# A change to a kernel

A Trainium2 kernel in raw Bass. Each change is traced through the code before it is run; then its result is given, and at the end why.

## The inputs

From the reference program:

~~~python
D_MODEL = 1024
BATCH = 1
SEQ = 256
DEPTH = 2
GROUP_WIDTH = D_MODEL // 4
HEAD_DIM = 64
N_HEADS_GROUP = GROUP_WIDTH // HEAD_DIM
D_MIX = 4 * GROUP_WIDTH
MOBA_BLOCK = 256
MOBA_TOPK = 3
MOBA_Q_CHUNK = 32
MLA_Q_RANK = 192
MLA_KV_RANK = 128
MLA_NOPE = 64
MLA_ROPE = 32
MLA_V = HEAD_DIM
MLA_QK = MLA_NOPE + MLA_ROPE
SB_Q_BLOCK = 128
SSM_HEADDIM = 64
SSM_HEADS = GROUP_WIDTH // SSM_HEADDIM
SSM_GROUPS = 2
SSM_STATE = 64
SSM_CONV = 4
SSM_CHUNK = 128
SSM_XBC = GROUP_WIDTH + 2 * SSM_GROUPS * SSM_STATE
D_FF = 2816
FFN_CONV = 3
ROPE_THETA = 10000.0
ATTN_Q_BLOCK = 128
EPS = 1e-6
MOBA_COLS = 3 * GROUP_WIDTH
MLA_COLS = MLA_Q_RANK + MLA_KV_RANK + MLA_ROPE
SB_COLS = 3 * GROUP_WIDTH
SSM_COLS = GROUP_WIDTH + SSM_XBC + SSM_HEADS
IN_COLS = MOBA_COLS + MLA_COLS + SB_COLS + SSM_COLS
CHUNK = 64
N_META = 16
META_PAD = CHUNK - N_META
A_HEADS = 8
IDX_HEADS = 8
IDX_DIM = 64
DSA_MAX_K = 256
A_QBLK = 64
B_HEADS = 8
B_VDIM = 2 * HEAD_DIM
C_HEADS = 8
C_KV_HEADS = 2
def setup_inputs(seed=0):
    out = dict(first_inputs(seed))
    for name, value in second_inputs(seed + 1).items():
        if name != "x":
            out[name + "_2"] = value
    return out
def setup_inputs(seed=0):
    import zlib
    import numpy as np
    out = dict(_drawn_inputs(seed))
    spreads = {}
    factors = {'ssm_conv_b': 3.555,
     'ffn_conv_b': 2.813,
     'ffn1_norm_2': 3.292,
     'ffn2_norm_2': 3.893,
     'ev_a_q_norm_2': 8.0,
     'ev_a_k_norm_2': 8.0,
     'od_c_q_norm_2': 8.0,
     'od_c_k_norm_2': 8.0,
     'od_c_sinks_2': 8.0,
     'od_d_scale_2': 4.419}
    for name, (base, spread) in spreads.items():
        noise = np.random.default_rng([zlib.crc32(name.encode()), seed]).standard_normal(out[name].shape)
        drawn = base * np.exp(spread * noise) if base else spread * noise
        out[name] = __import__('jax').numpy.asarray(drawn.astype(out[name].dtype))
    for name, factor in factors.items():
        out[name] = (out[name] * factor).astype(out[name].dtype)
    return out
~~~

## The kernel

This version passes the check below. Parts that the changes do not touch are left out, as marked.

~~~python
from collections import namedtuple
from contextlib import ExitStack
import numpy as np
import concourse.bass as bass
from concourse import mybir
F32 = mybir.dt.float32
F32R = mybir.dt.float32r
I32 = mybir.dt.int32
ALU = mybir.AluOpType
ACT = mybir.ActivationFunctionType
AX = mybir.AxisListType
P = 128
D = 1024
KD = D // P
SEQ = 256
META = 16
TT = SEQ + META
DEPTH = 2
FF = 2816
KF = FF // P
NSPLIT = KF + KD
WIN, WOUT = KD * 2 * P, KF * P
HD = 64
TOPK = min(256, SEQ // 4)
# ... lines 25 to 29 left out
RETAINED = [(0, 128), (128, 128), (256, META)]
# ... lines 31 to 37 left out
SIGNALS = '''
# ... lines 39 to 45 left out
    v_ready v_zero kr_ready qk_ready pv_done pv_copied
    sm_qk sm_nb sm_exp sm_p sm_pt sm_ptc
# ... lines 48 to 54 stand in the diff
    def ffn(f):
        nonlocal split
        for j in range(NSPLIT):
            split += 1
# ... lines 59 to 81 left out
    return out
EARLY = (0, 1, 5)
# ... lines 84 to 94 stand in the diff
def columns(widths):
    at, out = 0, {}
# ... lines 97 to 106 left out
CC = columns([("ident", 128), ("ones", 128), ("blk", 128), ("rot", 128), ("rot_mla", 128), ("later", 128),
# ... lines 108 to 153 left out
    for kt, (t0, tl) in enumerate(RETAINED):
# ... lines 155 to 162 left out
    for qt, (t0, tl) in enumerate(KEYS3):
# ... lines 164 to 167 left out
def build_program(nc, wmix, wfi, wfo, wmla, params, consts, masks, xin, positions, out):
    chunks = plan_chunks()
    mix_at = {}
    at = 0
    for source, width, _ in chunks:
        if source[0] == "mix":
            mix_at[source[1]] = at
            at += P * width
    out_at = at
    with ExitStack() as ctx:
# ... lines 178 to 183 stand in the diff
        con = sb("con", [P, CC["end"]])
        mask = sb("mask", [P, 3, TT])
        rstd = sb("rstd", [P, TT])
# ... lines 187 to 193 stand in the diff
                return ffn_ctx.enter_context(nc.sbuf_tensor(name, shape, dt))
            split = sbf("split", [P, 4, WOUT])
            whi, wlo = [split[:, i, :] for i in range(2)], [split[:, 2 + i, :] for i in range(2)]
            Hhi, Hlo = sbf("Hhi", [P, KD, TT]), sbf("Hlo", [P, KD, TT])
            hidhi, hidlo = sbf("hidhi", [P, KF, TT]), sbf("hidlo", [P, KF, TT])
        more = sb("more", [P, 4 * WOUT])
        G = sb("G", [P, 8, TT])
        HP = G
        wm = sb("wm", [P, WM])
        H = sb("H", [P, KD, TT])
        early_at = [t[:].rearrange("p k t -> p (k t)")[:, 0:WIN] for t in (H, G)]
# ... lines 205 to 210 stand in the diff
        IQ, IK = PT[:, 0, :, :], PT[:, 1, 0, :]
        posi = PT[:, 0, 0, 0:SEQ].bitcast(I32)
# ... lines 213 to 217 left out
        cols = small[:, 29:45]
# ... lines 219 to 231 left out
        lane_a = Lane(0, (W0, W1, W2), QK, VP, PT, PB, negmax, rowsum, sinkex)
        wc = (spare(PT_AT + 8 * SEQ, [4, SEQ]), spare(PT_AT + 12 * SEQ, [4, SEQ]), PT[:, 2, :, :])
        lane_mb = Lane(12, wc, QK, VP, PT, PB, negmax, rowsum, None)
        lane_ml = Lane(4, wb, spare(QK_AT, [8, TT]), vb, spare(PT_AT, [2, 4, SEQ]), spare(PB_AT, [4, TT]), small[:, 1:5],
# ... lines 236 to 241 stand in the diff
            place += 4 * (TT - t0)
        lane_b2 = Lane(4, wb, spare(QK_AT, [8, TT]), spare(QK_AT + 8 * TT, [3, 8, P]), ret_pt, None, None, None, None)
        lane_b3 = Lane(4, wb, QK, VP, spare(PT_AT, [3, 4, TT]), spare(PB_AT, [4, TT]), small[:, 1:5], small[:, 5:9],
                       small[:, 9:13])
        SBQ = MIX[:, 8:12, 0:SEQ]
# ... lines 247 to 263 left out
        S = Signals(*[ctx.enter_context(nc.semaphore(n)) for n in SIGNALS.split()])
        def C(name, width, rows=P):
# ... lines 266 to 268 left out
        ident, ones, blk = C("ident", P), C("ones", P), C("blk", P)
        def wat(slot, n, w):
            return wa[:, slot, 0:n * w].rearrange("p (k c) -> p k c", k=n)
        WA = (S.wa0, S.wa1)
# ... lines 273 to 282 left out
        def norm_plan(lane, T, n, src, dst, ms=None, gains=None, rows=P, width=P, one=None, groups=None, rot=None,
                      post=None, scaled=False, sig=shared, tall=None):
            src = lane.at + src if isinstance(src, int) else src
            ms = src if ms is None else lane.at + ms
            groups = tuple(range(n)) if groups is None else groups
            widths = width if isinstance(width, tuple) else (width,)
            return NormPlan(lane, T, n, src, ms, dst, gains, rows, widths, ones if one is None else one, groups, rot,
                            post, scaled, sig, tall or (rows,) * n)
        def per_head(a, n):
            return a.unsqueeze(1).to_broadcast([a.shape[0], n, a.shape[1]])
        def moba_qk(l):
            return norm_plan(lane_mb, SEQ, 4, 0, QK[:, 0:4, 0:SEQ], gains=[A(f"mobaq{l}")] * 2 + [A(f"mobak{l}")] * 2,
                             width=HD, one=blk, rot=rope64, sig=of_moba)
# ... lines 296 to 303 left out
        def mla_qk(l, k):
            return norm_plan((lane_ml, lane_mk)[k], SEQ, 4, 0, lane_ml.QK[0:96, 4 * k:4 * k + 4, 0:SEQ],
                             gains=[A(f"mlak{l}" if k else f"mlaq{l}", 0, 96)] * 4, rows=96, width=96, rot=rope_mla, sig=of_mla)
        def ssm_out(l):
            return norm_plan(lane_ss, SEQ, 2, wb[2][:, 0:2, 0:SEQ], MIX[:, 6:8, 0:SEQ], ms=0,
                             gains=[A(f"ssmg{l}", i) for i in range(2)], width=256, groups=(0, 0), sig=of_ssm)
# ... lines 310 to 316 stand in the diff
            return qk[HD * (h % 2):HD * (h % 2) + HD, t, :]
        def soft1():
# ... lines 319 to 348 left out
        def chunk_counter():
            taken = [0]
            def take(n=1):
                taken[0] += n
                return taken[0] - n
# ... lines 354 to 356 left out
        def _(sp):
            sp.dma_start(X[:, :, META:TT], xin[:, 0:KD * SEQ].rearrange("p (k t) -> p k t", k=KD)).then_inc(S.x_in, 16)
            sp.dma_start(par[:], params).then_inc(S.par_in, 16)
            take = chunk_counter()
# ... lines 361 to 364 left out
            def load_mix(n):
                for _ in range(n):
                    c = take()
                    source, width, _done = chunks[c]
                    slot_free(c)
                    src = wmix[mix_at[source[1]]:mix_at[source[1]] + P * width].rearrange("(p w) -> p w", p=P)
                    sp.dma_start(wa[:, c % 2, 0:width], src).then_inc(WA[c % 2], 16)
            def load_early(f, j):
                sp.dma_start(early_at[j], wfi[f * KF + j]).then_inc(EARLY_IN[j], 16)
            def load_ffn(f):
                early = 2 if f in EARLY else 0
                c = take(NSPLIT - early) - early
                for j in range(early, early + 2):
                    slot_free(c + j)
                    sp.dma_start(wa[:, (c + j) % 2, 0:WIN], wfi[f * KF + j]).then_inc(WA[(c + j) % 2], 16)
                with sp.Fori(0, (KF - 2 - early) // 4) as i:
                    for r in range(4):
                        slot = (c + r) % 2
                        sp.wait_ge(S.w_lo, 4 * i + (NSPLIT * f + early + r + 1))
                        sp.dma_start(wa[:, slot, 0:WIN], wfi[bass.ds(i * 4 + (f * KF + 2 + early + r), 1)].rearrange(
                            "o p w -> (o p) w")).then_inc(WA[slot], 16)
                for j in range(KF - early, KF):
                    slot_free(c + j)
                    sp.dma_start(wa[:, (c + j) % 2, 0:WIN], wfi[f * KF + j]).then_inc(WA[(c + j) % 2], 16)
                for m in range(KD):
                    slot_free(c + KF + m)
                    sp.dma_start(wa[:, (c + m) % 2, 0:WOUT], wfo[f * KD + m]).then_inc(WA[(c + m) % 2], 16)
# ... lines 392 to 397 left out
            sp.dma_start(wa[:, 0, 0:MIX1[0] // 2], first[:, 0:MIX1[0] // 2]).then_inc(S.w_first, 16)
            sp.dma_start(wa[:, 0, MIX1[0] // 2:MIX1[0]], first[:, MIX1[0] // 2:MIX1[0]]).then_inc(WA[0], 16)
# ... lines 400 to 421 left out
            width = 12 * 256
# ... lines 423 to 442 left out
        def _(pe):
            upto, take = counter(), chunk_counter()
            acts, xs, ffns, norms = [4], [0], [0], [0]
            def landed(c):
                pe.wait_ge(WA[c % 2], 16 * (c // 2 + 1))
# ... lines 448 to 472 left out
            def tiles(w, cuts, T, src=None, kt=KD, rows=P):
                src = H if src is None else src
                for c0, m, place in cuts:
                    for k in range(kt):
                        if k == 4 and second_half[0] is not None:
                            pe.wait_ge(S.h_ready, second_half[0])
                            second_half[0] = None
                        mm = pe.matmul(places[T][0:m, place, 0:T], w[0:rows, k, c0:c0 + m], src[0:rows, k, 0:T],
                                       start=k == 0, stop=k == kt - 1)
                return mm
            def tokens(w, c0, n, toks, spots, src=None, kt=KD):
                src = H if src is None else src
                for (t0, tl), (bank, at) in zip(toks, spots):
                    for k in range(kt):
                        mm = pe.matmul(PS[0:tl, bank, at:at + n], src[:, k, t0:t0 + tl], w[:, k, c0:c0 + n],
                                       start=k == 0, stop=k == kt - 1)
                return mm
            def use(c, base, n, w):
                assert take() == base + c
                return wat(landed(base + c), n, w)
            def mean_square(q):
                ps, W = places[q.T], q.lane.W
                pe.wait_ge(q.sig.sq, upto(q.sig.sq))
                for i, g in enumerate(q.groups):
                    mm = pe.matmul(ps[0:q.rows, q.ms + g, 0:q.T], q.one[0:q.tall[i], 0:q.rows], W[1][0:q.tall[i], i, 0:q.T],
                                   start=g not in q.groups[:i], stop=g not in q.groups[i + 1:])
                mm.then_inc(q.sig.ms, 1)
                upto(q.sig.rs)
# ... lines 501 to 532 left out
            def mixer1(l):
# ... lines 534 to 648 left out
                for kt in range(2):
                    for n in range(2):
                        c0 = (2 * kt + n) * P
# ... lines 652 to 657 left out
                for kt in range(2):
                    for g in range(2):
                        lo, c0 = HD * g, 256 * kt
# ... lines 661 to 665 left out
                wo = [use(6, base, KD, P * PER1)]
# ... lines 667 to 694 left out
            def attend_scores(a, qt):
# ... lines 696 to 700 left out
                for i, (q, k) in enumerate(a.heads):
# ... lines 702 to 704 left out
                    if i == 1:
                        meta(0)
                        meta(1).then_inc(S.sm_even, 1)
                pe.wait_ge(S.sm_even, upto(S.sm_even))
# ... lines 709 to 728 left out
            def even():
# ... lines 730 to 733 left out
                dsa = [sparse_plan(g) for g in range(2)]
                jobs, visits = [0], [0]
                def fill(name, w=None):
                    f = jobs[0]
                    assert FILL[f][0] == name
# ... lines 739 to 753 stand in the diff
                    if v:
                        pe.wait_ge(S.ix_relu, upto(S.ix_relu))
# ... lines 756 to 767 left out
                def token_parts(w, kt, bank):
                    t0, tl = KEYS3[kt]
                    for j in range(KD):
                        mm = pe.matmul(PS[0:tl, bank, :], H[:, j, t0:t0 + tl], w[:, j, :], start=j == 0, stop=j == 7)
                        if j == 7:
                            mm.then_inc(S.dv_in, 1)
                        if j % 2:
                            yield
                def decay_scores(g, kt):
                    t0, tl = RETAINED[kt]
                    if kt:
                        pe.wait_ge(S.rt_m, upto(S.rt_m))
                    for j in range(4):
                        h = 4 * g + j
                        mm = pe.matmul(PS[0:tl, at + j, 0:TT - t0], half(4 + h // 2, h, lane.QK)[:, t0:t0 + tl],
                                       half(h // 2, h, lane.QK)[:, t0:TT], start=True, stop=True)
                    mm.then_inc(S.rt_s, 1)
                def retained(g):
                    pe.wait_ge(S.rt_m, upto(S.rt_m))
                    for j in range(4):
                        for kt, (t0, tl) in enumerate(RETAINED):
                            mm = pe.matmul(PS[:, at + j, t0:TT], lane.VP[0:tl, kt, 4 * g + j, :], lane.PT[kt][0:tl, j, :],
                                           start=kt == 0, stop=kt == 2)
                    mm.then_inc(S.rt_pv, 1)
                from_gained(use(0, base, KD, 512), [(P * i, P, i) for i in range(4)], TT, 6).then_inc(S.prod_done, 1)
                normed_input()
                w = use(1, base, KD, 136)
                tiles(w, [(0, P, 4)], TT)
                tokens(w, P, 8, KEYS3, [(5, 0), (5, 8), (5, 16)]).then_inc(S.prod_done, 1)
# ... lines 797 to 808 left out
                for _ in token_parts(wv, 1, 3):
                    logits()
                pe.wait_ge(S.dv_out, 1)
                tokens(wv, 0, 512, KEYS3[2:], [(2, 0)]).then_inc(S.dv_in, 1)
# ... lines 813 to 821 stand in the diff
                for a in dsa:
                    attend_scores(a, 0)
# ... lines 824 to 834 stand in the diff
                    attend_transposes(a, 1)
                fill("rk", w)
# ... lines 837 to 890 stand in the diff
                pe.wait_ge(S.nr_done, upto(S.nr_done))
                for m in range(KD):
                    if m == 4:
                        pe.wait_ge(S.out2_in, 16)
                        wo.append(VP_out)
                    if m == 6:
                        pe.wait_ge(S.out3_in, 16)
# ... lines 898 to 902 left out
            def odd():
# ... lines 904 to 907 left out
                def stream(i):
                    if i >= 2:
                        pe.wait_ge(S.dx_out, i - 1)
                    mm = tiles(wd, [(P * (3 - i), P, 6 + i % 2)], TT)
                    mm.then_inc(S.dx_tile, 1) if i < 3 else mm.then_inc(S.prod_done, 1)
                def window_project(m, ks, first, last):
                    w = wo[m // PER_ODD]
                    for j in ks:
                        c0 = P * (m % PER_ODD)
# ... lines 917 to 920 left out
                from_gained(use(0, base, KD, 512), [(P * i, P, i) for i in range(4)], TT, 6).then_inc(S.prod_done, 1)
# ... lines 922 to 924 left out
                tokens(w, 256, P, KEYS3, [(7, 0), (7, P), (7, 2 * P)]).then_inc(S.prod_done, 1)
# ... lines 926 to 947 left out
                pe.wait_ge(S.pool_y, upto(S.pool_y))
# ... lines 949 to 951 left out
                wo = [use(4, base, KD, P * PER_ODD)]
# ... lines 953 to 955 left out
                pe.wait_ge(S.mix_ready, upto(S.mix_ready))
# ... lines 957 to 968 left out
            def product3(o, hi, lo, xhi, xlo, first, last):
                pe.matmul(o, hi, xhi, start=first, stop=False)
                pe.matmul(o, hi, xlo, start=False, stop=False)
                return pe.matmul(o, lo, xhi, start=False, stop=last)
            def ffn(T, plain=True):
# ... lines 974 to 976 left out
                def pair(i, r, new=False, xhi=Hhi, xlo=Hlo, group=1):
# ... lines 978 to 981 left out
                    hi, lo = (w[r % 2][:, 0:WIN].rearrange("p (k c) -> p k c", k=KD) for w in (whi, wlo))
# ... lines 983 to 1008 left out
                with pe.Fori(0, 2) as i:
                    for r in range(4):
                        pe.wait_ge(S.w_lo, 4 * i + (n + KF + r + 1))
                        pe.wait_ge(S.x_tile, 4 * i + (xs[0] - 4 + r + 1)) if xs[0] >= 4 else None
                        hi, lo = (w[r % 2][:, 0:WOUT].rearrange("p (k c) -> p k c", k=KF) for w in (whi, wlo))
# ... lines 1014 to 1033 left out
        def _(act):
            upto, take = counter(), chunk_counter()
# ... lines 1036 to 1041 left out
            def use_exp_and_ln():
                act.preload_act_table_set("natural_log_exp_and_others")
# ... lines 1044 to 1053 left out
            def round_chunk(c, n, width, i=0):
                slot = c % 2
# ... lines 1056 to 1096 left out
            def soft_exp(a, qt):
                q0, ql = a.tiles[qt]
                pb, keys = a.lane.PB, q0 + ql
# ... lines 1100 to 1112 left out
            def mixer1(l):
# ... lines 1114 to 1137 left out
                act.copy(SBQ, places[SEQ][:, 0:4, :]).then_inc(S.qk_ready, 1)
# ... lines 1139 to 1150 left out
                act.copy(ZS[:, :, 0:SEQ], places[SEQ][:, 12:14, :]).then_inc(S.z_out, 1)
# ... lines 1152 to 1154 left out
                act.activation(ZS[:, :, 0:SEQ], ZS[:, :, 0:SEQ], ACT.Silu).then_inc(S.ssm_xc, 1)
# ... lines 1156 to 1192 left out
            def attend_exp(a, qt):
                ql, keys = KEYS3[qt][1], sum(KEYS3[qt])
# ... lines 1195 to 1209 left out
            def even():
# ... lines 1211 to 1213 left out
                dsa = [sparse_plan(g) for g in range(2)]
                jobs, visits = [0], [0]
                def filled_tile(name):
                    f = jobs[0]
# ... lines 1218 to 1229 stand in the diff
                    jobs[0] += 1
                def relu():
# ... lines 1232 to 1234 left out
                    if v >= 2:
                        act.wait_ge(S.ix_acc, v - 1)
# ... lines 1237 to 1242 stand in the diff
                    relu()
                product(base + 2)
                squares_of(q)
                for _ in range(4):
                    relu()
# ... lines 1248 to 1296 stand in the diff
            def odd():
                base = take(4)
                q, k = qk2(lane_a, "odq", 4, 0, True), qk2(lane_b3, "odk", 2, 4)
                swa = [window_plan(g) for g in range(2)]
                def stream(i):
                    act.wait_ge(S.dx_tile, i + 1) if i < 3 else product(base + 2)
                    act.copy(DX[:, 3 - i, :], PS[:, 6 + i % 2, 0:TT]).then_inc(S.dx_out, 1)
# ... lines 1304 to 1333 left out
            def ffn(T, nxt, conv=None):
# ... lines 1335 to 1337 left out
                def pair(i, r, prepare, first=False):
# ... lines 1339 to 1355 left out
                    act.activation(W2[:, r % 2, 0:T], W1[:, 2 * (r % 2), 0:T], ACT.Silu).then_inc(S.silu_done, 1)
# ... lines 1357 to 1413 left out
        def _(dve):
            upto, take = counter(), chunk_counter()
# ... lines 1416 to 1428 left out
            def input_norm_split(T, t0, gain):
                dve.wait_ge(S.rstd_ready, upto(S.rstd_ready))
                def tiles(j):
                    return (W0, W1)[j // 2][:, 2 * (j % 2):2 * (j % 2) + 2, 0:T]
# ... lines 1433 to 1701 left out
            def even():
# ... lines 1703 to 1708 left out
                dsa = [sparse_plan(g) for g in range(2)]
# ... lines 1710 to 1713 left out
                def weighted_logits():
                    v = visits[0]
                    qt, pair = v // 4, v % 4
                    ql, keys, sc, adm = tile(qt)
# ... lines 1718 to 1723 left out
                        if j == 0:
                            chain(ins)
# ... lines 1726 to 1735 stand in the diff
                    dve.tensor_tensor(out=pk, in0=pk, in1=adm, op=ALU.add).then_inc(S.picked_ready, 1)
                    dve.wait_ge(S.picked_ready, upto(S.picked_ready))
                def values_of(kt):
                    tl = KEYS3[kt][1]
                    dve.wait_ge(S.dv_in, kt + 1)
                    copy_heads(VP, tl, kt, 0, 8, PS[0:tl, (2, 3, 2)[kt], :]).then_inc(S.dv_out, 1)
                def turned_tile(name, i):
                    f = FILL.index((name, i))
                    dve.wait_ge(S.fill_in, f + 1)
                    ins = dve.tensor_tensor(out=wb[1 + (name == "turn_k")][:, i, :], in0=PS[:, f % 2, 0:TT], in1=C("rsin", TT),
                                            op=ALU.mult)
                    ins.then_inc((S.ring0, S.ring1)[f % 2], 1)
                def roped(kk):
# ... lines 1749 to 1751 left out
                    if kk:
                        ins.then_inc(S.ret_ready, 1)
                    else:
                        chain(ins)
                        dve.tensor_tensor(out=x, in0=x, in1=C("rq", 4 * TT).rearrange("p (m t) -> p m t", m=4), op=ALU.mult)
                def decayed(g, kt):
                    t0, tl = RETAINED[kt]
                    dve.wait_ge(S.rt_s, upto(S.rt_s))
                    for j in range(4):
                        c0 = CC["kdec"] + 8 * kt + 4 * g + j
                        ins = dve.scalar_tensor_tensor(out=lane.PT[kt][0:tl, j, :], in0=PS[0:tl, at + j, 0:TT - t0],
                                                       scalar=con[0:tl, c0:c0 + 1], in1=C("tri", TT)[0:tl, 0:TT - t0],
                                                       op0=ALU.mult, op1=ALU.mult)
                    ins.then_inc(S.rt_m, 1)
                def gated(g):
                    r = ret_out(g)
                    chain(normalised(r))
                    dve.tensor_tensor(out=r.dst, in0=r.lane.W[2][:, :, 0:TT], in1=r.post, op=ALU.mult).then_inc(S.nr_done, 1)
                    upto(S.nr_done)
                product(base)
                dve.tensor_tensor(out=IQ[:, :, :], in0=PS[:, 0:4, 0:TT], in1=per_head(rstd[:, 0:TT], 4),
# ... lines 1773 to 1785 left out
                for _ in range(3):
# ... lines 1787 to 1815 stand in the diff
                for kt, (t0, tl) in enumerate(KEYS3):
# ... lines 1817 to 1821 left out
            def attend_max(a, qt):
                (q0, ql), n, b = KEYS3[qt], P * qt, a.bank
                pb, mk, negmax = a.PB[0:ql, :, 0:META + n], a.masks[0:ql, qt, :], a.negmax[0:ql, :]
                dve.wait_ge(S.sm_qk, upto(S.sm_qk))
                if qt > a.first:
                    dve.wait_ge(S.sm_pt, transposed[a.head0])
                ins = dve.tensor_tensor(out=pb[:, :, 0:META], in0=PS[0:ql, b + 2, 0:4 * META].rearrange("p (h c) -> p h c", h=4),
                                        in1=per_head(mk[:, 0:META], 4), op=ALU.add)
                if n:
                    ins = dve.tensor_tensor(out=pb[:, :, META:META + n], in0=places[SEQ][0:ql, 2 * b:2 * b + 4, 0:n],
                                            in1=per_head(mk[:, META:META + n], 4), op=ALU.add)
                chain(ins)
                chain(dve.tensor_reduce(out=negmax, in_=pb, axis=AX.X, op=ALU.max))
                if a.sink:
                    sk = par[0:ql, PC["sink"] + a.head0:PC["sink"] + a.head0 + 4]
                    chain(dve.scalar_tensor_tensor(out=negmax, in0=negmax, scalar=-HD ** -0.5,
                                                   in1=nsink[0:ql, a.head0:a.head0 + 4], op0=ALU.mult, op1=ALU.min))
                    dve.tensor_tensor(out=a.sinkex[0:ql, :], in0=negmax, in1=sk, op=ALU.add).then_inc(S.sm_nb, 1)
                else:
                    dve.tensor_scalar(negmax, negmax, -HD ** -0.5, None, ALU.mult).then_inc(S.sm_nb, 1)
            def attend_divide(a, qt):
                ql, keys = KEYS3[qt][1], sum(KEYS3[qt])
                pb, rowsum = a.PB[0:ql, :, 0:keys], a.rowsum[0:ql, :]
                dve.wait_ge(S.sm_exp, upto(S.sm_exp))
                if a.sink:
                    chain(dve.tensor_tensor(out=rowsum, in0=rowsum, in1=a.sinkex[0:ql, :], op=ALU.add))
                chain(dve.reciprocal(rowsum, rowsum))
                dve.tensor_tensor(out=pb, in0=pb, in1=rowsum.unsqueeze(2).to_broadcast([ql, 4, keys]),
                                  op=ALU.mult).then_inc(S.sm_p, 1)
                transposed[a.head0] = upto(S.sm_pt)
# ... lines 1852 to 1854 left out
            def pooled_tile(g):
                dve.wait_ge(S.dx_out, 4 - g)
# ... lines 1857 to 1866 left out
                if g == 0:
                    ins.then_inc(S.pool_y, 1)
            def odd():
# ... lines 1870 to 1900 left out
                ins.then_inc(S.mix_ready, 1)
# ... lines 1902 to 1904 left out
            def ffn(T, t0, gain, scale, nxt, conv=None):
# ... lines 1906 to 1914 left out
                def pair(i, r, hi, lo, prepare, first=False):
# ... lines 1916 to 1946 left out
                    dve.tensor_tensor(out=lo, in0=full, in1=hi.bitcast(F32), op=ALU.subtract).then_inc(S.act_done, 1)
# ... lines 1948 to 1957 left out
                with dve.Fori(ahead, KF // 4) as i:
                    for r in range(4):
                        hi, lo = (t[:, bass.ds(4 * i + r, 1), 0:T].rearrange("p o t -> p (o t)") for t in (hidhi, hidlo))
# ... lines 1961 to 2009 left out
def tile_rows(w, rows=P):
    k = w.shape[0] // rows
    out = np.zeros((P, k, w.shape[1]), w.dtype)
    out[:rows] = w.reshape(k, rows, w.shape[1]).transpose(1, 0, 2)
    return out.reshape(P, -1)
def layout_weights(i):
    mix = []
    def add(w, rows=P):
        mix.append(tile_rows(w, rows).ravel())
    for l in range(DEPTH):
# ... lines 2020 to 2029 left out
        for c0 in range(0, D, P * PER1):
            add(i["w_out"][l][:, c0:c0 + P * PER1])
    w = i["ev_w_in_2"][0]
# ... lines 2033 to 2040 stand in the diff
    add(w[:, 0:512])
    add(np.concatenate([w[:, 512:576]] * 2 + [w[:, 576:640]] * 2 + [w[:, 640:768]], 1))
    add(w[:, 768:1280])
    add(i["od_d_mix_2"][0].transpose(1, 0, 2).reshape(P, 512))
    for c0 in range(0, D, P * PER_ODD):
# ... lines 2046 to 2048 left out
    ins = [i["ffn_w_in"][0], i["ffn_w_in"][1], i["ffn1_w_in_2"][0], i["ffn2_w_in_2"][0], i["ffn1_w_in_2"][1], i["ffn2_w_in_2"][1]]
# ... lines 2050 to 2064 left out
    def put(name, a, at=0):
# ... lines 2066 to 2117 left out
~~~

## The check

Each version is built for the chip and then run in the instruction-level simulator with its race detector on. The run must end, and the outputs must be finite and agree with the reference within bounds. A version can fail by a data race, a semaphore race, a deadlock, NaN or inf, wrong values, a read of memory that it has not written, or a refusal by the build. The simulator fills memory that was never written with NaN and refuses most reads of bytes that still belong to an earlier tile. The race detector takes semaphore waits and drains, with what follows from them, as order. Queue order serves between TensorE's matmuls and transposes, except in the row-tile case below; on another engine it does not order a compute instruction's write after an earlier compute instruction's read, whatever the distance. It also counts as data races, when nothing orders them, two engines on one PSUM bank and 32-partition quadrant, reads included; two matmuls from different row tiles of one tiling mode into one bank and quadrant; and two Pool instructions in which different Q7 cores both read or both write the same 16 partitions, the cores being counted from each operand's start partition. A wait on an engine's compute instruction covers its earlier compute instructions. Most reads of SBUF or PSUM bytes last written under another tensor's name are refused, padding included.

## Change 1, to the kernel above

~~~diff
--- before.py
+++ after.py
@@ -48,7 +48,7 @@
     sb_z sb_na sb_l sb_sp sb_tail sb_arg sb_e sb_a
     ssm_init ssm_conv ssm_xc ssm_na ssm_l ssm_dt ssm_tr ssm_v ssm_sel ssm_cb ssm_arg ssm_e ssm_m ssm_y
     iq_ready ix_logit ix_relu ix_acc ix_ready iw_ready picked_ready
-    rt_s rt_m rt_pv gate_ready dx_tile dx_out sm_even pool_y fill_in ring0 ring1 ret_ready dv_in dv_out out2_in out3_in mix_ready'''
+    rt_s rt_m rt_pv gate_ready dx_tile dx_out sm_even pool_y ev_hi ev_lo ev_xhi ev_xlo fill_in ring0 ring1 ret_ready dv_in dv_out out2_in out3_in mix_ready'''
 Signals = namedtuple("Signals", SIGNALS)
 def plan_chunks():
     out, mix, products, split = [], 0, 0, 0
@@ -84,11 +84,13 @@
 PER1 = 4
 MIX1 = [KD * 384, KD * 512, KD * 512, KD * 512, KD * 256, KD * 512] + [KD * P * PER1] * (KD // PER1)
 MIX_EVEN = [KD * 512, KD * 136] + [KD * 512] * 9 + [12 * 256] * 2
-FILL = [(name, i) for name, n in (("rq", 4), ("rk", 4), ("v0", 3), ("turn_q", 4), ("turn_k", 4), ("gate0", 4), ("v1", 3),
-                                  ("gate1", 4)) for i in range(n)]
+FILL = [(name, i) for name, cols in (("rq", range(4)), ("rk", range(4)), ("v0", range(4)), ("turn_q", range(4)),
+                                     ("turn_k", range(4)), ("v1", range(4)), ("v0t", range(3)), ("gate0", range(4)),
+                                     ("gate1", range(2)), ("v1t", range(3)), ("gate1", range(2, 4))) for i in cols]
+SPLIT_EVEN = ("rq", "rk", "v0", "v1", "gate0", "gate1")
 def filled(name):
     return ("fill_in", max(f for f, job in enumerate(FILL) if job[0] == name) + 1)
-EVEN_FREE = [None, None, None, ("dv_in", 3), None] + [filled(n) for n in ("rq", "rk", "v0", "gate0", "v1", "gate1")] + [None] * 2
+EVEN_FREE = [None, None, None, ("dv_in", 3), None] + [filled(n) for n in SPLIT_EVEN] + [None] * 2
 PER_ODD = 4
 MIX_ODD = [KD * 512, KD * 384, KD * 512, 4 * 128] + [KD * P * PER_ODD] * (KD // PER_ODD)
 WM = 2 * 384 + 4 * 96 + 256
@@ -178,6 +180,10 @@
         def sb(name, shape, dt=F32):
             return ctx.enter_context(nc.sbuf_tensor(name, shape, dt))
         PS = ctx.enter_context(nc.psum_tensor("PS", [P, 8, 512], F32))
+        def over(name, shape):
+            with ExitStack() as shared_place:
+                return shared_place.enter_context(nc.sbuf_tensor(name, shape, F32R))
+        wa_lo = over("wa_lo", [P, 2, KD * 512])
         wa = sb("wa", [P, 2, KD * 512])
         X = sb("X", [P, KD, TT])
         par = sb("par", [P, PC["end"]])
@@ -187,7 +193,9 @@
         sq = sb("sq", [P, 2, TT])
         sqsum = sb("sqsum", [P, TT])
         W0, W1, W2 = (sb(f"W{i}", [P, 4, TT]) for i in range(3))
+        rope_hi = over("rope_hi", [P, KD * P])
         rope = sb("rope", [P, 4, SEQ])
+        own_hi = sb("own_hi", [P, KD * P], F32R)
         small = sb("small", [P, 64])
         with ExitStack() as ffn_ctx:
             def sbf(name, shape, dt=F32R):
@@ -205,6 +213,9 @@
         picked = sb("picked", [P, 3, TT])
         QK = sb("QK", [P, 8, TT])
         VP = sb("VP", [P, 3, 8, P])
+        with ExitStack() as mix_ctx:
+            mix_ctx.enter_context(nc.sbuf_tensor("mix_head", [P, 4, TT], F32))
+            Elo = mix_ctx.enter_context(nc.sbuf_tensor("Elo", [P, KD, TT], F32R))
         MIX = sb("MIX", [P, 12, TT])
         PT = sb("PT", [P, 3, 4, TT])
         PB = sb("PB", [P, 4, TT])
@@ -236,6 +247,8 @@
                        small[:, 5:9], None)
         lane_mk = lane_ml._replace(at=8, W=wc)
         lane_ss = lane_ml._replace(at=8, W=(wb[2], wb[1], wb[0]))
+        Ehi, RET = Hhi, QK
+        piece_hi = (split[:].rearrange("p a b -> p (a b)")[:, 10 * P * KD:11 * P * KD], own_hi[:], rope_hi[:])
         ret_pt, place = [], QK_AT + 8 * TT + 24 * P
         for t0, _ in RETAINED:
             ret_pt.append(spare(place, [4, TT - t0]))
@@ -310,7 +323,7 @@
         def qk2(lane, name, n, t0, scaled=False):
             return norm_plan(lane, TT, n, 0, QK[:, t0:t0 + n, :], gains=[A(name)] * n, width=HD, one=blk, scaled=scaled)
         def ret_out(g):
-            return norm_plan(lane_b2, TT, 4, 0, MIX[:, 4 + 4 * g:8 + 4 * g, :], width=P, post=G[:, 4 * g:4 * g + 4, :])
+            return norm_plan(lane_b2, TT, 4, 0, RET[:, 4 * g:4 * g + 4, :], width=P, post=RET[:, 4 * g:4 * g + 4, :])
         def soft_plan(lane, T, tiles, heads, masks, scale):
             return SoftPlan(lane, T, tiles, heads, masks, scale)
         def half(t, h, qk=QK):
@@ -739,15 +752,29 @@
                     i, bank = FILL[f][1], f % 2
                     if f >= 2:
                         pe.wait_ge((S.ring0, S.ring1)[bank], f // 2)
-                    if name in ("v0", "v1"):
-                        mm = tokens(w, 0, 512, RETAINED[i:i + 1], [(bank, 0)])
+                    if name in ("v0t", "v1t"):
+                        last = FILL.index((name[:2], 3))
+                        pe.wait_ge((S.ring0, S.ring1)[last % 2], last // 2 + 1)
+                        pe.wait_ge((S.ring0, S.ring1)[1 - last % 2], (last - 1) // 2 + 1)
+                        t0, tl = RETAINED[i]
+                        for h in range(4):
+                            mm = pe.transpose(PS[0:tl, bank, P * h:P * h + P], H[:, 4 * (name == "v1t") + h, t0:t0 + tl], ident)
                     elif name in ("turn_q", "turn_k"):
                         mm = pe.matmul(PS[:, bank, 0:TT], C("rot", P), lane.QK[:, 4 * (name == "turn_k") + i, :], start=True,
                                        stop=True)
                     else:
-                        mm = tiles(w, [(P * i, P, bank)], TT)
+                        n = 4 * SPLIT_EVEN.index(name) + i
+                        pe.wait_ge(S.ev_lo, n + 1)
+                        hi = piece_hi[n % 3].rearrange("p (k c) -> p k c", k=KD)
+                        lo = wa_lo[:, w, KD * P * i:KD * P * (i + 1)].rearrange("p (k c) -> p k c", k=KD)
+                        for k in range(KD):
+                            mm = product3(PS[:, bank, 0:TT], hi[:, k, :], lo[:, k, :], Ehi[:, k, :], Elo[:, k, :], k == 0,
+                                          k == KD - 1)
                     mm.then_inc(S.fill_in, 1)
                     jobs[0] += 1
+                def slot(c):
+                    assert take() == base + c
+                    return (base + c) % 2
                 def logits():
                     v = visits[0]
                     (q0, ql), pair = KEYS3[v // 4], v % 4
@@ -813,9 +840,11 @@
                 pe.wait_ge(S.nr_rs, upto(S.nr_rs, 0))
                 tiles(use(4, base, KD, 512), [(P * i, P, at + i) for i in range(4)], TT).then_inc(S.prod_done, 1)
                 pe.wait_ge(S.ix_relu, upto(S.ix_relu))
-                w = use(5, base, KD, 512)
+                w = slot(5)
+                pe.wait_ge(S.ev_xlo, 1)
                 fill("rq", w)
                 mean_square(k)
+                fill("rq", w)
                 fill("rq", w)
                 pe.wait_ge(S.nr_done, upto(S.nr_done, 2))
                 pe.wait_ge(S.dv_out, 3)
@@ -824,11 +853,11 @@
                 fill("rq", w)
                 for a in dsa:
                     attend_transposes(a, 0)
-                fill("rq", w)
+                w = slot(6)
+                fill("rk", w)
                 for a in dsa:
                     pe.wait_ge(S.sm_ptc, upto(S.sm_ptc))
                     attend_scores(a, 1)
-                w = use(6, base, KD, 512)
                 fill("rk", w)
                 fill("rk", w)
                 for a in dsa:
@@ -837,54 +866,61 @@
                 for a in dsa:
                     pe.wait_ge(S.sm_ptc, upto(S.sm_ptc))
                     attend_scores(a, 2)
-                fill("rk", w)
-                w = use(7, base, KD, 512)
-                fill("v0", w)
+                w = slot(7)
+                for _ in range(3):
+                    fill("v0", w)
                 for a in dsa:
                     attend_transposes(a, 2)
                 fill("v0", w)
                 for a in dsa:
                     pe.wait_ge(S.sm_ptc, upto(S.sm_ptc))
                     attend_values(a)
-                fill("v0", w)
                 for name in ("turn_q", "turn_k"):
                     for _ in range(4):
                         fill(name)
-                w = use(8, base, KD, 512)
-                fill("gate0", w)
-                fill("gate0", w)
+                w = slot(8)
+                for _ in range(3):
+                    fill("v1", w)
                 pe.wait_ge(S.pv_copied, upto(S.pv_copied, 2))
                 pe.wait_ge(S.ret_ready, 1)
                 decay_scores(0, 0)
-                fill("gate0", w)
+                fill("v1", w)
                 decay_scores(0, 1)
+                for _ in range(3):
+                    fill("v0t")
+                w = slot(9)
                 fill("gate0", w)
                 decay_scores(0, 2)
-                w = use(9, base, KD, 512)
-                fill("v1", w)
+                fill("gate0", w)
                 retained(0)
-                fill("v1", w)
+                fill("gate0", w)
                 mean_square(ret_out(0))
-                fill("v1", w)
-                w = use(10, base, KD, 512)
+                fill("gate0", w)
+                w = slot(10)
                 pe.wait_ge(S.nr_rs, upto(S.nr_rs, 0))
-                for kt in range(3):
-                    fill("gate1", w)
-                    decay_scores(1, kt)
+                decay_scores(1, 0)
+                fill("gate1", w)
+                decay_scores(1, 1)
+                fill("gate1", w)
+                decay_scores(1, 2)
+                for _ in range(3):
+                    fill("v1t")
                 fill("gate1", w)
                 retained(1)
+                fill("gate1", w)
+                mean_square(ret_out(1))
                 wo = [use(11, base, 12, 256)]
-                pe.wait_ge(S.ring0, 15)
-                pe.wait_ge(S.ring1, 15)
+                pe.wait_ge(S.ring0, 19)
+                pe.wait_ge(S.ring1, 19)
                 pe.wait_ge(S.nr_done, upto(S.nr_done))
                 def project(m, ks):
                     for j in ks:
-                        mm = pe.matmul(PS[:, m, 0:TT], wo[m // 2][:, j, P * (m % 2):P * (m % 2) + P], MIX[:, j, :],
+                        mm = pe.matmul(PS[:, m, 0:TT], wo[m // 2][:, j, P * (m % 2):P * (m % 2) + P],
+                                       MIX[:, j, :] if j < 4 else RET[:, j - 4, :],
                                        start=j == 0, stop=j == 11)
                     return mm
                 for m in (0, 1):
                     project(m, range(8))
-                mean_square(ret_out(1))
                 wo.append(use(12, base, 12, 256))
                 for m in (2, 3):
                     project(m, range(8))
@@ -1218,12 +1254,14 @@
                     assert FILL[f][0] == name
                     i, bank = FILL[f][1], f % 2
                     act.wait_ge(S.fill_in, f + 1)
-                    if name in ("v0", "v1"):
-                        tl, g = RETAINED[i][1], name == "v1"
+                    if name in ("v0t", "v1t"):
+                        tl, g = RETAINED[i][1], name == "v1t"
                         ins = act.copy(lane.VP[0:tl, i, 4 * g:4 * g + 4, :],
                                        PS[0:tl, bank, :].rearrange("p (h d) -> p h d", h=4))
+                    elif name in ("v0", "v1"):
+                        ins = act.copy(H[:, 4 * (name == "v1") + i, :], PS[:, bank, 0:TT])
                     elif name in ("gate0", "gate1"):
-                        ins = act.activation(G[:, 4 * (name == "gate1") + i, :], PS[:, bank, 0:TT], ACT.Silu)
+                        ins = act.activation(RET[:, 4 * (name == "gate1") + i, :], PS[:, bank, 0:TT], ACT.Silu)
                     else:
                         ins = act.copy(lane.QK[:, 4 * (name == "rk") + i, :], PS[:, bank, 0:TT])
                     ins.then_inc((S.ring0, S.ring1)[bank], 1)
@@ -1237,6 +1275,13 @@
                     act.activation(W0[0:ql, 2 * (v % 2):2 * (v % 2) + 2, 0:q0 + ql], PS[0:ql, 0:2, 0:q0 + ql],
                                    ACT.Relu).then_inc(S.ix_relu, 1)
                     visits[0] += 1
+                def round_piece(n):
+                    c = base + 5 + n // 4
+                    act.wait_ge(WA[c % 2], 16 * (c // 2 + 1))
+                    if n >= 3:
+                        act.wait_ge(S.fill_in, FILL.index((SPLIT_EVEN[(n - 3) // 4], (n - 3) % 4)) + 1)
+                    at = KD * P * (n % 4)
+                    act.copy(piece_hi[n % 3], wa[:, c % 2, at:at + KD * P]).then_inc(S.ev_hi, 1)
                 product(base + 1)
                 act.copy(IK, PS[:, 4, 0:TT]).then_inc(S.ix_ready, 1)
                 for _ in range(4):
@@ -1248,49 +1293,74 @@
                 roots_of(q)
                 for _ in range(4):
                     relu()
+                act.copy(Ehi[:], H[:]).then_inc(S.ev_xhi, 1)
+                for n in range(3):
+                    round_piece(n)
                 product(base + 4)
                 squares_of(k)
                 filled_tile("rq")
+                round_piece(3)
                 roots_of(k)
                 upto(S.nr_done, 2)
                 filled_tile("rq")
+                round_piece(4)
+                filled_tile("rq")
+                round_piece(5)
                 for a in dsa:
                     attend_exp(a, 0)
                 filled_tile("rq")
                 for a in dsa:
                     attend_copies(a, 0)
-                filled_tile("rq")
+                round_piece(6)
+                filled_tile("rk")
+                round_piece(7)
                 for a in dsa:
                     attend_exp(a, 1)
                 filled_tile("rk")
+                round_piece(8)
                 filled_tile("rk")
+                round_piece(9)
                 for a in dsa:
                     attend_copies(a, 1)
                 filled_tile("rk")
+                round_piece(10)
                 for a in dsa:
                     attend_exp(a, 2)
-                filled_tile("rk")
-                filled_tile("v0")
+                for n in range(11, 14):
+                    filled_tile("v0")
+                    round_piece(n)
                 for a in dsa:
                     attend_copies(a, 2)
                 filled_tile("v0")
-                filled_tile("v0")
+                round_piece(14)
                 upto(S.pv_done, 2)
                 jobs[0] += 8
-                for _ in range(4):
+                for n in range(15, 19):
+                    filled_tile("v1")
+                    round_piece(n)
+                for _ in range(3):
+                    filled_tile("v0t")
+                for n in range(19, 21):
                     filled_tile("gate0")
-                use_exp_and_ln()
-                filled_tile("v1")
+                    round_piece(n)
                 act.wait_ge(S.rt_pv, 1)
                 squares_of(ret_out(0))
-                filled_tile("v1")
+                filled_tile("gate0")
+                round_piece(21)
+                use_exp_and_ln()
                 roots_of(ret_out(0))
-                filled_tile("v1")
-                for _ in range(4):
-                    filled_tile("gate1")
-                use_exp_and_ln()
+                filled_tile("gate0")
+                round_piece(22)
+                filled_tile("gate1")
+                round_piece(23)
+                filled_tile("gate1")
+                for _ in range(3):
+                    filled_tile("v1t")
+                filled_tile("gate1")
                 act.wait_ge(S.rt_pv, 2)
                 squares_of(ret_out(1))
+                filled_tile("gate1")
+                use_exp_and_ln()
                 roots_of(ret_out(1))
                 upto(S.nr_done, 2)
                 project_out(TT, 0, "ffn2g0", 2, False)
@@ -1726,10 +1796,17 @@
                     ins.then_inc(S.ix_acc, 1)
                     dve.wait_ge(S.ix_acc, v + 1)
                     visits[0] += 1
-                def pick(qt):
+                def rest_piece(n):
+                    c, at = base + 5 + n // 4, KD * P * (n % 4)
+                    dve.wait_ge(S.ev_hi, n + 1)
+                    dve.tensor_tensor(out=wa_lo[:, c % 2, at:at + KD * P], in0=wa[:, c % 2, at:at + KD * P],
+                                      in1=piece_hi[n % 3].bitcast(F32), op=ALU.subtract).then_inc(S.ev_lo, 1)
+                def pick(qt, between=None):
                     ql, keys, sc, adm = tile(qt)
                     pk = picked[0:ql, qt, 0:keys]
-                    for _ in range(min(TOPK, keys) // 8):
+                    for i in range(min(TOPK, keys) // 8):
+                        if i == 4 and between is not None:
+                            rest_piece(between)
                         chain(dve.max(out=top8[0:ql, :], in_=sc))
                         chain(dve.match_replace(out=sc, in_to_replace=top8[0:ql, :], in_values=sc, imm_value=TAKEN))
                     chain(dve.tensor_scalar(pk, sc, TAKEN / 2, NEG, ALU.is_ge, ALU.mult))
@@ -1787,29 +1864,59 @@
                     weighted_logits()
                 values_of(1)
                 pick(0)
+                dve.wait_ge(S.ev_xhi, 1)
+                dve.tensor_tensor(out=Elo[:], in0=H[:], in1=Ehi[:].bitcast(F32), op=ALU.subtract).then_inc(S.ev_xlo, 1)
                 values_of(2)
                 pick(1)
-                pick(2)
+                pick(2, 0)
+                for n in range(1, 4):
+                    rest_piece(n)
                 normalised(k).then_inc(S.nr_done, 1)
                 upto(S.nr_done, 2)
                 dve.wait_ge(S.nr_done, upto(S.nr_done, 0))
-                for qt in range(3):
-                    for a in dsa:
-                        attend_max(a, qt)
-                    for a in dsa:
-                        attend_divide(a, qt)
+                rest_piece(4)
+                for a in dsa:
+                    attend_max(a, 0)
+                for a in dsa:
+                    attend_divide(a, 0)
+                rest_piece(5)
+                rest_piece(6)
+                for a in dsa:
+                    attend_max(a, 1)
+                for a in dsa:
+                    attend_divide(a, 1)
+                for n in range(7, 10):
+                    rest_piece(n)
+                for a in dsa:
+                    attend_max(a, 2)
+                rest_piece(10)
+                for a in dsa:
+                    attend_divide(a, 2)
+                for n in range(11, 15):
+                    rest_piece(n)
                 for a in dsa:
                     attend_out(a)
                 for name in ("turn_q", "turn_k"):
                     for i in range(4):
                         turned_tile(name, i)
                 roped(0)
+                rest_piece(15)
                 roped(1)
-                for kt in range(3):
-                    decayed(0, kt)
+                rest_piece(16)
+                rest_piece(17)
+                decayed(0, 0)
+                decayed(0, 1)
+                rest_piece(18)
+                decayed(0, 2)
+                rest_piece(19)
+                rest_piece(20)
                 gated(0)
-                for kt in range(3):
-                    decayed(1, kt)
+                rest_piece(21)
+                decayed(1, 0)
+                rest_piece(22)
+                decayed(1, 1)
+                rest_piece(23)
+                decayed(1, 2)
                 gated(1)
                 project_out(TT, 0, "ffn2g0", 2, False)
             def window_values_in():
@@ -2033,8 +2140,10 @@
     b0 = 2120
     add(w[:, 1536:2048])
     add(np.concatenate([w[:, 2048:2112], w[:, 2048:2112], w[:, 2112:2120]], 1))
-    for c0 in (0, 1024, 512, b0, b0 + 512, b0 + 1024, b0 + 2048, b0 + 1536, b0 + 2560):
+    for c0 in (0, 1024, 512):
         add(w[:, c0:c0 + 512])
+    for c0 in (b0, b0 + 512, b0 + 1024, b0 + 1536, b0 + 2048, b0 + 2560):
+        mix.append(np.concatenate([tile_rows(w[:, c:c + P]) for c in range(c0, c0 + 512, P)], 1).ravel())
     for j in range(2):
         add(i["ev_w_out_2"][0][:, 256 * j:256 * j + 256])
     w = i["od_w_in_2"][0]
~~~

### Trace

1. The hunks, in order.
- SIGNALS gains `ev_hi ev_lo ev_xhi ev_xlo`.
- FILL becomes 38 jobs in a new order; `SPLIT_EVEN` and `EVEN_FREE` follow it.
- `over` lays `wa_lo` on `wa` and `rope_hi` on `rope`. `own_hi` adds 4 KiB per partition.
- `Elo` is laid on `MIX[:,4:12]`; `Ehi` is `Hhi` (on G); `RET` is `QK`; piece 0 of `piece_hi` is words 10240..11263 of `split`.
- `ret_out` takes both dst and post from `RET`.
- PE: fills become `product3`, `v0t`/`v1t` become transposes, `use` becomes `slot`, and the schedule is reordered.
- ACT: value copies go to H, gates go to RET, `round_piece` is added, and the schedule is reordered.
- DVE: `rest_piece`, the Elo subtraction, and a reordered schedule.
- Host: the weight chunks are reordered and piece-tiled.

2. FILL indices: rq 0-3, rk 4-7, v0 8-11, turn_q 12-15, turn_k 16-19, v1 20-23, v0t 24-26, gate0 27-30, gate1 31-32, v1t 33-35, gate1 36-37. That is 38 jobs, 19 even and 19 odd, which matches `pe.wait_ge(S.ring0, 19)` and the same for ring1. `filled("gate1")` is 38.

3. Do the host chunks match? Previously gate0 used b0+2048 and v1 used b0+1536. Chunks 5..10 now carry b0, +512, +1024, +1536, +2048, +2560 for rq, rk, v0, v1, gate0, gate1. Each 128-column piece is stored as [8,128], as `lo` and `hi` view it. These match.

4. Names and sizes. `wa_lo` is 2x4096 words, like `wa`. DVE reads `wa` and writes the same elements as `wa_lo`; PE reads under `wa_lo`; the next DMA writes `wa`. `rope_hi` is 1024 words, and `rope` is 4x256 = 1024. The `mix_head` of 1088 words plus Elo's 2176 equals MIX's 3264. In `even()`'s projection PE reads only `MIX[:, j, :]` for j < 4 afterwards. Names agree on writer and reader.

5. Does the tail of `split` meet lane storage? `lane_b2` takes 2176+3072+1728 = 6976 words from QK_AT. With QK_AT at 3264 (three wb tiles), it would end at 10240. QK_AT, PT_AT and PB_AT are left out, so `lane_b3`'s PB cannot be placed. The location of `sc` is also left out. The SBUF total cannot be formed either.

6. Slot reuse. `round_piece(n)` for n >= 3 waits `fill_in` for the job of piece n-3. For n = 3 this is rq 0, value 1; for n = 11 it is v0 0, value 9; for n = 15 it is v1 0, value 21; for n = 23 it is gate1 0, value 32. PE has finished with `piece_hi[n % 3]` by then. DVE's read for n-3 precedes that through `ev_lo`. The reuse is ordered.

7. Can the first trips deadlock? ACT rounds pieces 0..2 freely. `pick(2, 0)` has 64//8 = 8 trips, so `rest_piece(0)` runs at i == 4 and gives ev_lo 1. PE fills rq 0, ACT reaches round 3, and DVE's `rest_piece(3)` gets ev_hi 4. Piece 4 needs rq 1, which needs ev_lo 2. Scores 0 follow rq 2 (ev_lo 3), which DVE has given before `attend_max(a, 0)`. No cycle here.

8. A middle trip. `rest_piece(9)` needs ev_hi 10, hence rk 2, hence ev_lo 7, given by `rest_piece(6)` before `attend_max(a, 1)`. `rest_piece(10)` needs rk 3, whose ev_lo 8 precedes it. PE waits for v0 2 at ev_lo 11 after scores 2, and DVE supplies that right after max 2. Chunk 8's DMA waits `filled("rk")` = 8, before piece 12. This advances.

9. The late trips. v1 0..2 need ev_lo 13..15, supplied before `attend_out`. `rest_piece(15)` needs v1 0, whose bank was released by the turned tiles. `decayed(0, 0)` sits after pieces 16 and 17, which need v1 1 and v1 2; both come before PE's `ret_ready` wait. `rest_piece(18)` needs v1 3, issued before `decay_scores(0, 1)`. Pieces 19 and 20 need gate0 0 and 1, both issued before `retained(0)`. No deadlock up to `gated(0)`.

10. H reuse: can ACT's v0 copies overwrite H under DVE's Elo subtraction? PE waits `ev_xlo` before the first rq fill, and ACT waits `fill_in` 9, so that path orders the write after the read. For `v0t`, last = 11 gives ring1 >= 6 and ring0 >= 6: all four copies are in H.

11. VP for `retained(0)`: jobs 24 and 26 are ring0's 13th and 14th increments, job 25 is ring1's 13th. gate0 0 (job 27) waits ring1 >= 13 and gate0 1 (job 28) waits ring0 >= 14. Both precede `retained(0)`, so those copies have landed.

12. The gates now meet `gated(0)`. ACT writes `RET[:, i, :]` under gate0. Its order is: gate0 0 with round 19; gate0 1 with round 20; `act.wait_ge(S.rt_pv, 1)`; `squares_of(ret_out(0))`; gate0 2 with round 21; `use_exp_and_ln()`; `roots_of(ret_out(0))`; then `filled_tile("gate0")`, which is gate0 3, and round 22. PE matches: gate0 2, `mean_square(ret_out(0))`, then gate0 3.

13. DVE's order is `rest_piece(20)`, `gated(0)`, `rest_piece(21)`. The waits on its path reach ev_hi 21 (piece 20, before `squares_of`) and the root signal needed by `chain(normalised(r))`. Then `in1=r.post` reads all of `RET[:, 0:4, :]`, including `RET[:, 3, :]`, and writes the same place. What orders ACT's write of gate0 3 before it? The root semaphore is incremented from `roots_of`, ahead of that write in ACT's stream. The first wait covering gate0 3 would be ev_hi 23 (round 22), and DVE waits for that in `rest_piece(22)`, after `gated(0)`. `fill_in` 31 or ring0/ring1 is not waited on in the printed `gated`.

14. Could the body of `normalised`, left out, close it? It is shared by q, k and ret plans, and is given only the plan. The same body serves the older schedule, where all of gate0 preceded `roots_of(ret_out(0))`. The plan names no gate semaphore. A wait on a compute instruction covers earlier compute instructions of that engine, never the later gate0 3.

15. The mirror case: group 1 has ACT do the last `filled_tile("gate1")`, then `roots_of(ret_out(1))`. That write is covered by the root signal. Only group 0 is exposed.

16. The later project reads are ordered: ring0/ring1 >= 19 and `nr_done` precede `RET[:, j - 4, :]`. They do not repair the earlier pair.

17. Weighing: the unordered pair is ACT's Silu write of `RET[:, 3, :]` against DVE's read and in-place write in `gated(0)`. It follows from program order on every schedule, since the detector takes only semaphores as order. If DVE goes first, values would also be wrong, but the race is reported at the access. Unseen storage offsets and SBUF space remain lesser risks. The forecast is a data race.

Verdict before the run: it fails with a data race (chance of passing: 6 in 100).

### Result

The version failed with a data race.

~~~text
RaceCondition: Single-core race (core 0)
READ(QK) without proper synchronization with prior op WRITE(QK) which is Activation instruction #591, but this READ is only synchronized with Activation instructions through #590.
Prior Instruction I-9246 : ACT Activation wait:S[fill_in]>=31 out=[dt.float32@QK_set+816:[[2176, 128], [1, 272]]] in=[dt.float32@PS_set:[[4096, 128], [1, 272]], 0, 1, 0] func=ActivationFunctionType.Silu  update:S[ring0]++1
Current Instruction I-11750 : DVE TensorTensor wait:S[dve_chain]>=346 out=[dt.float32@QK_set:[[2176, 128], [1, 1088]]] in=[dt.float32@more_set+2176:[[11264, 128], [1, 1088]], dt.float32@QK_set:[[2176, 128], [1, 1088]]] op=AluOpType.mult  update:S[nr_done]++1
~~~

## Trying a fix

Steps 12 and 13 found this. Activation #591, waiting for `fill_in` 31, is gate0 3's Silu into row 3 (816 = 3 x 272); the DVE multiply in `gated(0)` is covered only through #590. The write must precede `roots_of(ret_out(0))`, as group 1 already does.

~~~diff
--- before.py
+++ after.py
@@ -1348,7 +1348,7 @@
                 filled_tile("gate0")
                 round_piece(21)
+                filled_tile("gate0")
                 use_exp_and_ln()
                 roots_of(ret_out(0))
-                filled_tile("gate0")
                 round_piece(22)
                 filled_tile("gate1")
~~~

The root signal now follows all four gate0 writes, so the wait in `gated(0)` covers them. No cycle arises: PE issues gate0 3 after `mean_square(ret_out(0))`, needing only ring0 15 and `ev_lo` 20, both supplied before `gated(0)`. The Silu also comes before the table preload. Counts do not change. The risk is a second fault, in the group 1 tail, the projection or the odd layer's reuse of storage, none of which the failed run shows to be clean. Chance of passing: 80 in 100.

The patched version failed with a data race.

~~~text
RaceCondition: Single-core race (core 0)
READ(more) without proper synchronization with prior op WRITE(more) which is Activation instruction #598, but this READ is only synchronized with Activation instructions through #597.
Prior Instruction I-9262 : ACT TensorCopy wait:S[fill_in]>=36 out=[dt.float32@more_set+8000:[[11264, 16], [1, 512]]] in=[dt.float32@PS_set+512:[[4096, 16], [1, 512]]]  update:S[ring1]++1
Current Instruction I-5049 :  PE Matmult out=[dt.float32@PS_set+2304:[[4096, 128], [1, 16]]] in=[dt.float32@more_set+10176:[[11264, 16], [1, 16]], dt.float32@more_set+8000:[[11264, 16], [1, 128]]] start_tensor_calc=False stop_tensor_calc=True tile_size=(32, 128) tile_position=(0, 0) 
~~~

### A second try, on top of the first

The first fault is gone; one it hid now shows. ACT #598, which waits for `fill_in` 36, is job 35, v1t 2: its copy at word 8000 of `more` (5440 + 2 x 1024 + 4 x 128) is head 4 of `lane.VP` tile 2. PE reads those words in `retained(1)` (tile kt 2, head j 0) while ordered only through #597. Job 35 gives ring1's 18th increment. The fill before `retained(1)` is job 36, which waits for ring0 18, hence job 34; job 37, which waits for ring1 18, follows the read. The change's order with one gate1 fill after v1t leaves this gap; `retained(0)` has two fills after v0t. PE must wait for ring1 18 before `retained(1)`; this keeps the order of the fills.

~~~diff
--- before.py
+++ after.py
@@ -907,4 +907,5 @@
                     fill("v1t")
                 fill("gate1", w)
+                pe.wait_ge(S.ring1, 18)
                 retained(1)
                 fill("gate1", w)
~~~

Jobs 33 and 35 are ring1's 17th and 18th, and job 34 is ring0's 18th, so all three v1t copies are now ordered before `retained(1)`. ACT makes them before it waits for `rt_pv` 2, so no cycle arises. The 19th ring1 increment follows job 37, whose fill comes after this wait, so the semaphore is safe. What remains open is the tail: the projection from `RET`, `gated(1)`, and the odd layer and values that have not yet been reached. Chance of passing: 83 in 100.

The patched version passed the check.

The runs confirm both causes: the first patch removed the race on `QK` and showed the one on `more`; with both, the check passes. The base 5440 rests on a left-out `QK_AT`; the job follows from `fill_in` 36. The patched version was not run on a chip. Both faults are cured. The first try says that the write must precede `roots_of(ret_out(0))`; that is one cure, and a DVE wait for `ring0` 16 before the multiply in `gated(0)` would also order the pair. Given up: ACT's roots of group 0 no longer run ahead of `gate0` 3, and PE holds `retained(1)` for `v1t` 2.

## Why change 1 failed

The deciding rule is the check's: a wait on an engine's compute instruction covers that instruction and the engine's earlier compute instructions, and no later one. Before the change all four `filled_tile("gate0")` preceded `roots_of(ret_out(0))`, so the root signal covered them.

The same rule decides the second fault, on the two rings. Job 36's wait for `ring0` 18 covers ACT's copies through job 34, and not job 35, which `ring1` counts. Before the change four `gate1` fills stood between the last `v1` fill and `retained(1)`, so their waits covered both rings.

The Trainium skill's architecture overview says engines run in parallel and synchronize only through semaphores. So under the first fault a chip may use a stale gate, or the late Silu may overwrite the product (not run).

The trace in hindsight. Steps 12 to 14 decided the first fault and name the reported pair. Step 17's "the detector takes only semaphores as order" is false: the check takes semaphore waits and drains.

The trace missed the second race, which the run after the first try reported. Step 11 checked VP only for `retained(0)`, where two fills follow `v0t`, one on each ring; one fill stands between `v1t` and `retained(1)`. The patched version supplies the missing order with a wait on `ring1`.

Step 5's storage offsets and step 14's body of `normalised` rest on left-out lines; the first message settles step 14's doubt.

To carry over. When work is interleaved so that one engine's last write to a buffer moves after the instruction whose semaphore used to cover it, or so that fewer waits stand between that write and its reader, recompute which increment each reader's waits reach, for both groups and on each ring, and ask whether the last tile lies before it.
